# A change to a kernel

A Trainium2 kernel in Tile. Each change is traced through the code before it is run; then its result is given, and at the end why.

## The inputs

From the reference program:

~~~python
D_MODEL = 1024
BATCH = 1
SEQ = 512
DEPTH = 1
SSD_EXPAND = 2
D_INNER = SSD_EXPAND * D_MODEL
SSD_HEAD_DIM = 64
SSD_HEADS = D_INNER // SSD_HEAD_DIM
SSD_GROUPS = 4
SSD_HEADS_PER_GROUP = SSD_HEADS // SSD_GROUPS
D_STATE = 128
D_CONV = 5
SSD_CHUNK = 128
CONV_DIM = D_INNER + 2 * SSD_GROUPS * D_STATE
NORM_EPS = 1e-5
ATTN_HEAD_DIM = 64
DIL_PATTERNS = ((128, 1), (512, 4), (2048, 16))
N_PATTERNS = len(DIL_PATTERNS)
HEADS_PER_PATTERN = 4
ATTN_HEADS = N_PATTERNS * HEADS_PER_PATTERN
ATTN_WIDTH = ATTN_HEADS * ATTN_HEAD_DIM
ATTN_OUT_WIDTH = HEADS_PER_PATTERN * ATTN_HEAD_DIM
D_FF = 4 * D_MODEL
N_BRANCHES = 2
IN_SPLITS = (D_INNER, CONV_DIM, SSD_HEADS, SSD_HEADS, ATTN_WIDTH, ATTN_WIDTH, ATTN_WIDTH, N_BRANCHES * D_MODEL)
IN_COLS = sum(IN_SPLITS)
kernel_name = "hybrid_ssd_dilated_attn_gated_deepnorm"
_drawn_inputs = setup_inputs
def setup_inputs(seed: int = 0) -> dict:
    key = jax.random.key(seed)
    ks = jax.random.split(key, 24)
    beta = (8.0 * DEPTH) ** -0.25
    nrm = lambda k, shape: jax.random.normal(k, shape, dtype=jnp.float32)
    def dt_bias(k):
        dt = jnp.exp(jax.random.uniform(k, (SSD_HEADS,), minval=math.log(1e-3), maxval=math.log(1e-1)))
        return dt + jnp.log(-jnp.expm1(-dt))
    return {
        "x": nrm(ks[0], (BATCH, SEQ, D_MODEL)),
        "w_in": nrm(ks[1], (D_MODEL, IN_COLS)) * D_MODEL ** -0.5,
        "b_gate": 0.02 * nrm(ks[2], (N_BRANCHES * D_MODEL,)),
        "conv_w": nrm(ks[3], (D_CONV, CONV_DIM)) * D_CONV ** -0.5,
        "conv_b": 0.02 * nrm(ks[4], (CONV_DIM,)),
        "dt_bias_f": dt_bias(ks[5]),
        "dt_bias_b": dt_bias(ks[6]),
        "a_log_f": jnp.log(jax.random.uniform(ks[7], (SSD_HEADS,), minval=1.0, maxval=16.0)),
        "a_log_b": jnp.log(jax.random.uniform(ks[8], (SSD_HEADS,), minval=1.0, maxval=16.0)),
        "d_skip": 1.0 + 0.1 * nrm(ks[9], (SSD_HEADS,)),
        "ssd_norm_w": 1.0 + 0.1 * nrm(ks[10], (D_INNER,)),
        "w_proj_ssd": nrm(ks[11], (D_INNER, D_MODEL)) * D_INNER ** -0.5 * beta,
        "w_proj_attn": nrm(ks[12], (ATTN_OUT_WIDTH, D_MODEL)) * ATTN_OUT_WIDTH ** -0.5 * beta,
        "w_out": nrm(ks[13], (D_MODEL, D_MODEL)) * D_MODEL ** -0.5 * beta,
        "ln1_g": 1.0 + 0.1 * nrm(ks[14], (D_MODEL,)),
        "ln1_b": 0.02 * nrm(ks[15], (D_MODEL,)),
        "w_up": nrm(ks[16], (D_MODEL, D_FF)) * D_MODEL ** -0.5 * beta,
        "w_down": nrm(ks[17], (D_FF, D_MODEL)) * D_FF ** -0.5 * beta,
        "ln2_g": 1.0 + 0.1 * nrm(ks[18], (D_MODEL,)),
        "ln2_b": 0.02 * nrm(ks[19], (D_MODEL,)),
    }
def setup_inputs(seed=0):
    import zlib
    import numpy as np
    out = dict(_drawn_inputs(seed))
    spreads = {}
    factors = {'b_gate': 8.0,
     'conv_b': 8.0,
     'd_skip': 6.31,
     'ssd_norm_w': 3.61,
     'ln1_b': 2.86,
     'ln2_b': 2.859}
    for name, (base, spread) in spreads.items():
        noise = np.random.default_rng([zlib.crc32(name.encode()), seed]).standard_normal(out[name].shape)
        drawn = base * np.exp(spread * noise) if base else spread * noise
        out[name] = __import__('jax').numpy.asarray(drawn.astype(out[name].dtype))
    for name, factor in factors.items():
        out[name] = (out[name] * factor).astype(out[name].dtype)
    return out
~~~

## The kernel

This version passes the check below. Parts that the changes do not touch are left out, as marked.

~~~python
import math
from contextlib import ExitStack
import numpy as np
import concourse.bass as bass
import concourse.tile as tile
from concourse import mybir
from concourse._compat import with_exitstack
F32 = mybir.dt.float32
F32R = mybir.dt.float32r
AF = mybir.ActivationFunctionType
ALU = mybir.AluOpType
AX = mybir.AxisListType
P = 128
S = 512
D = 1024
KT = D // P
NCH = S // P
# ... lines 18 to 29 left out
PRIO = 100
TAIL = 4
VC = 416
QT = 1.36
QUOTA = [4, 4, 5, 15]
V_CW, V_CB, V_BG, V_DSK, V_NW = 0, 120, 144, 160, 176
def f32(ap):
    return ap.bitcast(F32)
@with_exitstack
def hybrid_layer_kernel(ctx: ExitStack, tc: tile.TileContext, t: dict, out: bass.AP):
    nc = tc.nc
    act, dve, pool, pe, dma = nc.scalar, nc.vector, nc.gpsimd, nc.tensor, nc.sync
    const = ctx.enter_context(tc.tile_pool(name="const", bufs=1))
    wp = ctx.enter_context(tc.tile_pool(name="wp", bufs=2))
    dram = ctx.enter_context(tc.tile_pool(name="dram", bufs=1, space=bass.MemoryType.DRAM))
    ident = const.tile([P, P], F32, name="ident")
# ... lines 46 to 48 left out
    dr_acr = dram.tile([64, S], F32, name="dr_acr")
    dr_ear = dram.tile([64, S], F32, name="dr_ear")
    dr_qk = dram.tile([12, P, S], F32, name="dr_qk")
    dr_v = dram.tile([S, 768], F32, name="dr_v")
    dr_gate = dram.tile([16, P, S], F32, name="dr_gate")
    dr_st = dram.tile([S, 8], F32, name="dr_st")
    dr_w0 = dram.tile([S, 4], F32, name="dr_w0")
    fillers = [("q", j) for j in range(6)] + [("k", j) for j in range(6)] + [("g", j) for j in range(16)]
    def col_tile(kind, j):
        base = {"z": 0, "x": 16, "B": 32, "C": 36, "q": 40, "k": 46, "g": 52}[kind]
        return t["w_in"][base + j]
    class Stream:
        def __init__(self):
            self.srcs, self.raw, self.hl, self.n, self.end = [], {}, {}, 0, None
        def add(self, ap, width=1024, hold=None):
            self.srcs.append((ap, width, hold))
        def load(self, i):
            if i < len(self.srcs) and i not in self.raw and (self.end is None or i < self.end):
                ap, width, hold = self.srcs[i]
                r = wp.tile([P, 1024], F32, name=f"wraw{i}", tag="wraw", bufs=3)
                self.raw[i] = r
# ... lines 70 to 76 stand in the diff
            if i < len(self.srcs) and i not in self.hl and (self.end is None or i < self.end):
                self.load(i)
                ap, width, hold = self.srcs[i]
                if hold and hold[0] not in held:
                    return
                r = self.raw[i]
                if hold:
                    h = held[hold[0]].tile([P, 1024], F32R, name=f"wh{i}", tag=f"h{hold[1]}", bufs=1)
                    l = held[hold[0]].tile([P, 1024], F32R, name=f"wl{i}", tag=f"l{hold[1]}", bufs=1)
                else:
# ... lines 87 to 104 stand in the diff
            self.prep(i)
            for j in range(i, i + 4):
                self.load(j)
            for j in range(i + 1, i + 1 + ahead):
                self.prep(j)
# ... lines 110 to 115 stand in the diff
        hl = [(sl(wh, k), rl) for k, (rh, rl) in enumerate(rs)]
        lh = [(sl(wl, k), rh) for k, (rh, rl) in enumerate(rs)]
        a, b = (hl, lh) if late == "w" else (lh, hl)
        seq = [p for pair in zip(hh, a) for p in pair] + b
        for n, (l, r) in enumerate(seq):
            ins = pe.matmul(ps, l, r, start=(first and n == 0), stop=(last and n == len(seq) - 1))
            if n % 6 == 5 and n < len(seq) - 1:
                last_mm[0] = ins
                yield QT
        last_mm[0] = ins
    def mm3(ps, ls, rs, first=True, last=True, check=True):
        n = len(ls)
        for i, ((lh, ll), (rh, rl)) in enumerate(zip(ls, rs)):
            pe.matmul(ps, lh, rh, start=(first and i == 0), stop=False, skip_group_check=not check)
            pe.matmul(ps, lh, rl, start=False, stop=False, skip_group_check=not check)
            ins = pe.matmul(ps, ll, rh, start=False, stop=(last and i == n - 1), skip_group_check=not check)
        return ins
    edge = ctx.enter_context(tc.tile_pool(name="edge", bufs=1, side="right"))
    edge.tile([P, 56], F32, name="edge")
    vq_ctx = ExitStack()
    vq = vq_ctx.enter_context(tc.tile_pool(name="vq", bufs=1, side="right"))
    ps_ctx = ExitStack()
    psp = ps_ctx.enter_context(tc.tile_pool(name="psp", bufs=2, space=bass.MemoryType.PSUM))
    def ps_tile(tag, name, bufs):
        return psp.tile([P, 512], F32, name=name, tag=tag, bufs=bufs)
    pa = ExitStack()
    cp = pa.enter_context(tc.tile_pool(name="cp", bufs=1))
    tri = cp.tile([P, 5, P], F32, name="tri")
    vec = cp.tile([P, 192], F32, name="vec")
    dtv = cp.tile([P, P], F32, name="dtv", tag="dtv", bufs=1)
    t_le, t_ge, t_gt, t_lt, ones = (tri[:, i, :] for i in range(5))
    xp = pa.enter_context(tc.tile_pool(name="xp", bufs=1))
    se = pa.enter_context(tc.tile_pool(name="se", bufs=2))
    class Work:
        late = None
        def tile(self, shape, dt, name, tag, bufs):
            home = se if tag in ("sq", "x", "acc", "B", "C") else self.late
            return home.tile(shape, dt, name=name, tag=tag, bufs=bufs)
    sp = Work()
    plan0 = [("B", 0), ("C", 0)] + [("x", j) for j in range(4)]
    mix = []
    nf = 0
    for g in range(GROUPS):
        conv = [] if g == 3 else [("B", g + 1), ("C", g + 1)] + [("x", 4 * g + 4 + j) for j in range(4)]
        light = [] if g else [("z", j) for j in range(4)]
        nz = [] if g == 3 else [("z", 4 * g + 4 + j) for j in range(4)]
        fl = fillers[nf:nf + QUOTA[g]]
        nf += QUOTA[g]
        while nz or fl:
            light += fl[:1] + nz[:1]
            fl, nz = fl[1:], nz[1:]
        seq, na, nb = [], len(light), len(conv)
        while light or conv:
            if light and (not conv or (na - len(light)) * (nb + 1) <= (nb - len(conv) + 1) * (na - 1)):
                seq.append(light.pop(0))
            else:
                seq.append(conv.pop(0))
        mix.append(seq)
    for k, j in plan0 + mix[0] + mix[1] + mix[2] + mix[3]:
        ws.add(col_tile(k, j))
    xh = [xp.tile([P, S], F32R, name=f"xh{k}") for k in range(KT)]
    xl = [xp.tile([P, S], F32R, name=f"xl{k}") for k in range(KT)]
    xs_hl = list(zip(xh, xl))
    warm = sp.tile([P, S], mybir.dt.bfloat16, name="warm", tag="sq", bufs=2)
    dve.memset(warm, 0.0)
    ps_w = ps_tile("tp", "ps_warm", 3)
# ... lines 182 to 230 stand in the diff
                for kind, ps, w in two:
                    pe.matmul(ps, w[wx][:, wk], xx[k], start=(k == 0 and n == 0), stop=(k == KT - 1 and n == 2))
        return two
    def v_dt_stage(two):
        LO, HI = slice(0, 256), slice(256, 512)
        a11, a12, a21, a22 = xr[:, 0:4, LO], xr[:, 4:8, LO], xr[:, 0:4, HI], xr[:, 4:8, HI]
# ... lines 237 to 274 stand in the diff
            for q in range(2):
                ps = chain[name][q][:, :VC]
                for k in range(4):
                    if p in straight:
                        k0, q0 = straight[p]
                        ts_ = slice((q0 + q) * P, (q0 + q + 1) * P)
# ... lines 281 to 319 stand in the diff
        dve.scalar_tensor_tensor(e, w1, -1.0, e, op0=ALU.add, op1=ALU.subtract)
        act.activation(w1, w1, AF.Ln)
        act.activation(d1, w1, AF.Exp, scale=-1.0)
        dve.tensor_mul(e, e, d1)
        dve.tensor_sub(w1, w1, e)
        dve.scalar_tensor_tensor(tok[:, :, 0:64], xb, 0.0, w1, op0=ALU.max, op1=ALU.add)
        dve.tensor_mul(tok[:, :, 64:128], tok[:, :, 0:64], na.unsqueeze(1).to_broadcast([P, NCH, 64]))
    def cumsum_stage():
        pc = ps_tile("tp", "ps_cum", 3)
        p4 = pc.rearrange("p (a c m) -> p a c m", a=2, c=NCH)
        af, ab = tok[:, :, 64:96], tok[:, :, 96:128]
        pe.matmul(p4[:, 0, :, 0:32], t_le, af, start=True, stop=True)
        pe.matmul(p4[:, 0, :, 32:64], t_ge, ab, start=True, stop=True)
        pe.matmul(p4[:, 1, :, 0:32], t_gt, af, start=True, stop=True)
        pe.matmul(p4[:, 1, :, 32:64], t_lt, ab, start=True, stop=True)
        act.copy(acr, p4[:, 0])
        act.activation(wdec, p4[:, 1], AF.Exp)
        dve.tensor_mul(wdec, wdec, tok[:, :, 0:64])
        pq = ps_tile("tp", "ps_tot", 3)
        pe.matmul(pq[:, :256].rearrange("p (c m) -> p c m", c=NCH), ones, tok[:, :, 64:128], start=True, stop=True)
        act.activation(etot.rearrange("p c m -> p (c m)"), pq[:, :256], AF.Exp)
        yield
        pr = ps_tile("tp", "ps_row", 3)
        for c in range(NCH):
            pe.transpose(pr[:64, c * P:(c + 1) * P], acr[:, c, :], ident)
        dve.tensor_scalar(acr[:, :, 32:64], acr[:, :, 32:64], -1.0, None, op0=ALU.mult)
        rows = sp.tile([64, S], F32, name="rows", tag="xw", bufs=1)
        act.copy(rows, pr[:64, :])
        dma.dma_start(dr_acr, rows)
        erows = sp.tile([64, S], F32, name="erows", tag="xwh", bufs=2)
        act.activation(erows, pr[:64, :], AF.Exp)
        dma.dma_start(dr_ear, erows)
    fm = {}
    def conv_silu(ps, ci, dst):
        w = lambda k: vec[:, V_CW + ci * 5 + k:V_CW + ci * 5 + k + 1]
        acc = sp.tile([P, S], F32, name=f"acc{ci}", tag="acc", bufs=2)
        act.activation(acc, ps, AF.Identity, bias=vec[:, V_CB + ci:V_CB + ci + 1], scale=w(2))
        for k, (o0, o1, i0, i1) in ((0, (2, S, 0, S - 2)), (1, (1, S, 0, S - 1)), (3, (0, S - 1, 1, S)), (4, (0, S - 2, 2, S))):
            dve.scalar_tensor_tensor(acc[:, o0:o1], ps[:, i0:i1], w(k), acc[:, o0:o1], op0=ALU.mult, op1=ALU.add)
        act.activation(dst, acc, AF.Tanh)
        dve.scalar_tensor_tensor(dst, dst, 1.0, acc, op0=ALU.add, op1=ALU.mult)
    def tile_task(kind, j):
        wh, wl = ws.get()
        ps = ps_tile("mm", f"ps_{kind}{j}", 3)
        yield from quarters(ps, wh, wl, xs_hl)
        evict(kind, j, ps)
        yield QT
    def evict(kind, j, ps):
        if kind == "x":
            dst = sp.tile([P, S], F32, name=f"x{j}", tag="x", bufs=8)
            conv_silu(ps, j, dst)
            fm["x", j] = dst
        elif kind in "BC":
            dst = sp.tile([P, S], F32, name=f"{kind}{j}", tag=kind, bufs=2)
            conv_silu(ps, (16 if kind == "B" else 20) + j, dst)
            fm[kind, j] = dst
        elif kind == "z":
            th = ys[j]
            act.activation(th, ps, AF.Tanh, scale=0.5)
            dve.scalar_tensor_tensor(th, th, 1.0, ps, op0=ALU.add, op1=ALU.mult)
        elif kind == "g":
            st = xp.tile([P, S], F32, name=f"g{j}", tag="stage", bufs=2)
            act.activation(st, ps, AF.Tanh, scale=0.5, bias=vec[:, V_BG + j:V_BG + j + 1])
            dma.dma_start(dr_gate[j], st)
        else:
            st = xp.tile([P, S], F32, name=f"{kind}{j}", tag="stage", bufs=2)
            sc = 0.125 if kind == "q" else 1.0
            if j < 2:
                act.activation(st, ps, AF.Copy, scale=sc)
            else:
                act.activation(st.rearrange("p (r i) -> p i r", r=4), ps.rearrange("p (i r) -> p i r", r=4), AF.Copy, scale=sc)
            dma.dma_start(dr_qk[{"q": 0, "k": 6}[kind] + j], st)
    last_mm = [None]
    def bg(seq):
        for k, j in seq:
            yield from tile_task(k, j)
    ch = lambda c: slice(c * P, (c + 1) * P)
# ... lines 397 to 400 left out
    def square_split(g):
        sqh = sp.tile([P, S], F32R, name=f"sqh{g}", tag="xw", bufs=1)
        sql = sp.tile([P, S], F32R, name=f"sql{g}", tag="G2", bufs=1)
        act.copy(sqh, tail[g])
        dve.tensor_sub(sql, tail[g], f32(sqh))
        if not onesr:
            onesr.append(cp.tile([P, P], F32R, name="onesr", tag="dtv", bufs=1))
            act.copy(onesr[0], ones)
        sq_hl[g] = sqh, sql
    def norm(g):
        ps = ps_tile("tp", f"ps_ms{g}", 3)
        for i, sq in enumerate(sq_hl.pop(g)):
            pe.matmul(ps, onesr[0], sq, start=(i == 0), stop=(i == 1))
        rr = sp.tile([P, S], F32, name=f"rr{g}", tag="sq", bufs=2)
        act.activation(rr, ps, AF.Ln, bias=epsv[:, 0:1], scale=1.0 / 512.0)
        act.activation(rr, rr, AF.Exp, scale=-0.5)
        for j in range(4 * g, 4 * g + 4):
            dve.scalar_tensor_tensor(ys[j], ys[j], vec[:, V_NW + j:V_NW + j + 1], rr, op0=ALU.mult, op1=ALU.mult)
    def y_out(ys_):
        pys = []
        for n, (g, pr, xt, ms, sqs) in enumerate(ys_):
            py = ps_tile(*(("y", f"ps_y{4 * g + pr}", 2) if n < 2 else ("tp", f"ps_y{4 * g + pr}", 3)))
            for c in range(NCH):
                for hh in range(2):
                    hs = slice((pr * 2 + hh) * HD, (pr * 2 + hh + 1) * HD)
                    pe.matmul(py[hh * HD:(hh + 1) * HD, ch(c)], xt[c][:, hs], ms[hh][:, ch(c)], start=True, stop=True)
            pys.append(py)
        for (g, pr, xt, ms, sqs), py in zip(ys_, pys):
            j = 4 * g + pr
            dve.tensor_add(fm["x", j], fm["x", j], py)
    def gate(ys_):
        for g, pr, xt, ms, sqs in ys_:
            j = 4 * g + pr
            dve.tensor_mul(ys[j], ys[j], fm["x", j])
            sq = sp.tile([P, S], F32, name=f"sq{j}", tag="sq", bufs=2)
# ... lines 436 to 438 left out
            sqs.append(sq)
# ... lines 440 to 449 left out
            be_of[j] = sp.tile([P, 2, S], F32, name=f"be{j}", tag="be", bufs=2)
            for hh in range(2):
                dma.dma_start(be_of[j][hh * HD:(hh + 1) * HD], dr_ear.rearrange("(d h) s -> h d s", d=2)[2 * j + hh:2 * j + hh + 1].to_broadcast([HD, 2, S]))
    def ssd(g):
        xs = [fm["x", 4 * g + j] for j in range(4)]
        B, C = fm["B", g], fm["C", g]
        ps = ps_tile("tp", f"ps_bt{g}", 3)
# ... lines 457 to 462 left out
        ps = ps_tile("tp", f"ps_cb{g}", 3)
# ... lines 464 to 475 left out
        for c0 in range(0, NCH, 2):
# ... lines 477 to 480 left out
            for ps, c in zip(pss, (c0, c0 + 1)):
                xtok = sp.tile([P, S], F32, name=f"xt{g}_{c}", tag="xt", bufs=4)
                act.copy(xtok, ps)
                xt.append(xtok)
            yield 2.0
        bc = lambda ap: ap.unsqueeze(2).to_broadcast([P, 8, HD])
# ... lines 487 to 489 left out
        def weigh(i, d, c):
            hs = slice(d * 32 + g * 8, d * 32 + g * 8 + 8)
            xw = sp.tile([P, S], F32, name=f"xw{g}_{d}_{c}", tag="xw", bufs=1)
            dve.tensor_mul(h3(xw), h3(xt[c]), bc(wdec[:, c, hs]))
            xwh = sp.tile([P, S], F32R, name=f"xwh{g}_{d}_{c}", tag="xwh", bufs=2)
            xwl = sp.tile([P, S], F32R, name=f"xwl{g}_{d}_{c}", tag="xwl", bufs=2)
            ins = act.copy(xwh, xw)
            dve.tensor_sub(xwl, xw, f32(xwh))
            xws.append((xwh, xwl))
            return ins
        weigh(*steps[0])
        ready = late[0]
        for n, (i, d, c) in enumerate(steps):
            hs = slice(d * 32 + g * 8, d * 32 + g * 8 + 8)
            if n < 5:
                ins = weigh(*steps[n + 1])
            yield 3.0
            ps = ps_tile("tp", f"ps_st{g}_{d}_{c}", 3)
            mm3(ps, [(bth[:, ch(c)], btl[:, ch(c)])], [xws[n]])
            nx = c + 1 if d == 0 else c - 1
            pv = sp.tile([P, S], F32, name=f"pv{g}_{d}_{nx}", tag="pv", bufs=6)
            if i == 0:
                act.copy(pv, ps)
            else:
                pool.tensor_mul(h3(pv), h3(prev[d, c]), bc(etot[:, c, hs]))
                with tc.high_priority(PRIO):
# ... lines 516 to 524 left out
        def head(pr, hh):
            h = g * 8 + pr * 2 + hh
            bf, bb = rows_of.pop((h, 0)), rows_of.pop((h, 1))
            U = sp.tile([P, S], F32, name=f"U{h}", tag="U", bufs=2)
            tag, bufs = (("G1", 4), ("G1", 4), ("xwh", 2), ("xwl", 2))[pr]
            G1 = sp.tile([P, S], F32, name=f"G1_{h}", tag=tag, bufs=bufs)
            for c in range(NCH):
                act.activation(U[:, ch(c)], bb[:, ch(c)], AF.Identity, bias=acr[:, c, 32 + h:33 + h])
            for c in range(NCH):
                dve.scalar_tensor_tensor(U[:, ch(c)], bf[:, ch(c)], acr[:, c, h:h + 1], U[:, ch(c)], op0=ALU.subtract, op1=ALU.min)
            load_rows(h + 2)
            act.activation(U, U, AF.Exp)
            for c in range(NCH):
                act.activation(G1[:, ch(c)], cb[0][:, c, :], AF.Copy, scale=tok[:, c, h:h + 1])
            if g == GROUPS - 1:
                for c in range(NCH):
                    dve.scalar_tensor_tensor(G1[:, ch(c)], cb[1][:, c, :], tok[:, c, 32 + h:33 + h], G1[:, ch(c)], op0=ALU.mult, op1=ALU.add)
            else:
                G2 = sp.tile([P, S], F32, name=f"G2_{h}", tag="G2", bufs=1)
                for c in range(NCH):
                    act.activation(G2[:, ch(c)], cb[1][:, c, :], AF.Copy, scale=tok[:, c, 32 + h:33 + h])
# ... lines 546 to 550 left out
        for pr in range(4):
# ... lines 552 to 556 left out
            be = be_of.pop(j)
            load_be(j + 1)
            po = [ps_tile("tp", f"ps_yo{j}_{d}", 3) for d in range(2)]
            for d in range(2):
                for c in range(1 - d, NCH - d):
# ... lines 562 to 566 left out
            dve.scalar_tensor_tensor(xs[pr], xs[pr], vec[:, V_DSK + j:V_DSK + j + 1], be[:, 0, :], op0=ALU.mult, op1=ALU.add)
            ms = []
            with tc.issue_after(ins.ins):
                ms.append(head(pr, 0))
# ... lines 571 to 575 left out
            ms.append(head(pr, 1))
            yield 7.0
            pend.append((g, pr, xt, ms, sqs))
        late[0] = pend
    def run(a, b, ta, tb):
        ua = ub = 0.0
        a, b = iter(a), iter(b)
        la = lb = True
        while la or lb:
            if la and (not lb or ua / ta <= ub / tb):
                try:
                    ua += next(a)
                except StopIteration:
                    la = False
            else:
                try:
                    ub += next(b)
                except StopIteration:
                    lb = False
    with tc.manual_schedule(engines={mybir.EngineType.PE}):
        v_dt_stage(first_tiles())
        vq_ctx.close()
        yp_ctx = ExitStack()
        yp = yp_ctx.enter_context(tc.tile_pool(name="yp", bufs=1, side="right", reuse_waits="tile"))
        ys = [yp.tile([P, S], F32, name=f"y{j}", tag="y", bufs=17) for j in range(16)]
        sp.late = pa.enter_context(tc.tile_pool(name="sp", bufs=2, reuse_waits="tile"))
        cums = cumsum_stage()
        for n, _ in enumerate(bg(plan0[3:])):
            if n in (3, 6):
                next(cums, None)
    with tc.manual_schedule(engines={mybir.EngineType.PE}):
        for g in range(GROUPS):
            rest = len(mix[g]) - (TAIL if g == 3 else 0)
            run(ssd(g), bg(mix[g][:rest]), 86.5 if g else 93.5, 4 * QT * rest)
        y_out(late[0])
        gate(late[0])
        for n, (k, j) in enumerate(mix[3][rest:]):
            for _ in tile_task(k, j):
                pass
            if n == 0:
                square_split(3)
            if n == 1:
                norm(3)
    pa.close()
    a_order = [(d, i) for i in range(2) for d in range(3)] + [(d, i) for d in range(3, 8) for i in range(2)]
    for n, (d, i) in enumerate(a_order):
        if n == 12:
            for q in range(2):
                ws.add(t["w_pa"][q], hold=("wb", q))
        ws.add(t["w_ps"][d, i])
        if n >= 12:
            ws.add(t["w_out"][n - 8], hold=("wo", n - 12))
    for k in range(4):
        ws.add(t["w_out"][k])
        if 0 < k <= NU:
            ws.add(t["w_up"][k - 1], hold=("wu", k - 1))
    mp = ExitStack()
    mx = mp.enter_context(tc.tile_pool(name="mx", bufs=1, reuse_waits="tile"))
# ... lines 634 to 641 left out
    for j in range(16):
        yl.append(yp.tile([P, S], F32R, name=f"yl{j}", tag="y", bufs=17))
        act.copy(yh[j], ys[j])
# ... lines 645 to 649 left out
    def attention():
# ... lines 651 to 656 left out
        def load_qk(n):
            dma.dma_start(qk[n][0], dr_qk[n])
            dma.dma_start(qk[n][1], dr_qk[6 + n])
# ... lines 660 to 666 left out
        b12 = ap.tile([P, 8, P], F32, name="b12")
        ptc = {(gg, jj): ap.tile([P, 4, P], F32, name=f"pt{gg}_{jj}") for gg in range(2) for jj in range(4)}
        tts = [ap.tile([P, 4, P], F32, name=f"tt{n}", tag="tt", bufs=3) for n in range(3)]
        st0 = ap.tile([P, NCH, 2, 4], F32, name="st0")
        stc = ap.tile([P, 2, 2, 4, 4], F32, name="stc")
        nm0 = ap.tile([P, NCH, 4], F32, name="nm0")
# ... lines 673 to 677 left out
        w0 = ap.tile([P, NCH, 4], F32, name="w0")
# ... lines 679 to 681 left out
        dma.dma_start(b0, t["bias0"])
        load_qk(1)
        dma.dma_start(b12, t["bias12"])
        kr = [(max(0, P * b - 64), min(S, P * b + 192)) for b in range(NCH)]
        yield 4.0
        def pair_tiles(n, name):
            tag, bufs = (("tp", 3), ("y", 2))[n]
            return [ps_tile(tag, f"{name}_{hh}", bufs) for hh in range(2)]
        for i in range(2):
            qf, kf = qk[i]
            for bp in range(2):
                pss = pair_tiles(bp, f"ps_s0_{i}{bp}")
                for bb in range(2):
# ... lines 695 to 697 left out
                    for hh in range(2):
                        pr = slice(hh * HD, (hh + 1) * HD)
                        pe.matmul(pss[hh][:, bb * 256 + o:bb * 256 + o + k1 - k0], qf[pr, b * P:(b + 1) * P], kf[pr, k0:k1], start=True, stop=True)
                for hh in range(2):
                    jj = 2 * i + hh
                    for bb in range(2):
# ... lines 704 to 708 left out
                        dve.reduce_max(st0[:, b, 0, jj:jj + 1], pt[:, :w], axis=AX.X)
                        nm = nm0[:, b, jj:jj + 1]
                        dve.tensor_scalar(nm, st0[:, b, 0, jj:jj + 1], -1.0, None, op0=ALU.mult)
                        act.activation(pt[:, :w], pt[:, :w], AF.Exp, bias=nm, accum_out=st0[:, b, 1, jj:jj + 1])
                yield 3.5
        dma.dma_start(vc, dr_v.rearrange("(i r) d -> i r d", r=4)[:, :, 0:512])
        dma.dma_start(v0[:, 1:4, :], dr_v[64:448, 512:768].rearrange("(c p) d -> p c d", p=P))
        dma.dma_start(v0[0:64, 0, :], dr_v[0:64, 512:768])
        dma.dma_start(v0[0:64, 4, :], dr_v[448:512, 512:768])
        dma.dma_start(dr_st.rearrange("(b p) m -> p b m", p=P), st0.rearrange("p b a j -> p b (a j)"))
# ... lines 719 to 837 left out
    def proj_a(d, i):
        wh, wl = ws.get()
        if i == 0:
            ps_a[d] = ps_tile("mm", f"ps_pa{d}", 3)
        ps = ps_a[d]
# ... lines 843 to 848 left out
    def proj_b(d):
        wh, wl = wb[d // 4]
# ... lines 851 to 853 left out
        ps = ps_tile("tp", f"ps_pb{d}", 3)
        mm3(ps, [(wh[:, (o + k) * P:(o + k + 1) * P], wl[:, (o + k) * P:(o + k + 1) * P]) for k in range(2)], list(zip(ath, atl)))
        dve.scalar_tensor_tensor(gb, gb, 1.0, ps, op0=ALU.add, op1=ALU.mult)
        dve.tensor_add(gb, gb, mixa[d])
        mixl.append(mx.tile([P, S], F32R, name=f"mixl{d}", tag="mix", bufs=9))
# ... lines 859 to 870 left out
    held["wb"] = wb_ctx.enter_context(tc.tile_pool(name="wbp", bufs=1, reuse_waits="tile"))
# ... lines 872 to 874 left out
        for _ in proj_a(d, i):
# ... lines 876 to 882 left out
    lp = ctx.enter_context(tc.tile_pool(name="lp", bufs=1, side="right", reuse_waits="tile"))
# ... lines 884 to 890 left out
    hf = hf_ctx.enter_context(tc.tile_pool(name="hf", bufs=1, side="right", reuse_waits="tile")).tile([P, KT, S], F32, name="hf")
# ... lines 892 to 898 left out
    def layer_norm_(r, g, eps, tag):
        st = lp.tile([P, 2, 6], F32, name=f"st{tag}", tag="bst", bufs=2)
# ... lines 901 to 910 left out
    ws.end = len(ws.srcs)
# ... lines 912 to 920 left out
    def out_mm(i, k, wh, wl):
        ts_ = slice(i * P, (i + 1) * P)
        for c in range(2):
            cs = slice(c * 512, (c + 1) * 512)
# ... lines 925 to 936 left out
    def out_tail(i):
# ... lines 938 to 941 left out
        for c in range(2):
            cs = slice(c * 512, (c + 1) * 512)
            dve.scalar_tensor_tensor(h1[i][:, cs], h1[i][:, cs], 2.0 * ALPHA, pso[i][c], op0=ALU.mult, op1=ALU.add)
        layer_norm(h1[i], g1, 0, f"a{i}")
    def h1_transpose(i):
        ts_ = slice(i * P, (i + 1) * P)
# ... lines 948 to 959 left out
        for _ in quarters(ps[:, ts_], wh, wl, [(h[:, ts_], l[:, ts_]) for h, l in ht_hl], "h"):
# ... lines 961 to 974 left out
    fp = ctx.enter_context(tc.tile_pool(name="fp", bufs=1, reuse_waits="tile"))
# ... lines 976 to 991 left out
    LO, HI = slice(0, 256), slice(256, 512)
# ... lines 993 to 1001 left out
    def act_sums():
        a11, a12, a21, a22 = hf[:, 0:4, LO], hf[:, 4:8, LO], hf[:, 0:4, HI], hf[:, 4:8, HI]
# ... lines 1004 to 1018 left out
            raw_w[n, j] = wp.tile([P, 1024], F32, name=f"pr{n}_{j}", tag="wraw", bufs=3)
# ... lines 1020 to 1022 left out
    def slot(name):
# ... lines 1024 to 1027 left out
            return [qp.tile([P, 1024], F32R, name=f"{name}{x}", tag=f"c{x}", bufs=2) for x in "hl"]
        s_ = slot_n[0] % 3
        slot_n[0] += 1
        if s_ < 2:
            return [wp.tile([P, 1024], F32R, name=f"{name}{x}", tag=f"w{x}", bufs=2) for x in "hl"]
        return [fp.tile([P, 1024], F32R, name=f"{name}{x}", tag=f"x{x}", bufs=1) for x in "hl"]
# ... lines 1034 to 1066 left out
    def qmul(ps, a, n, w, first):
        src, k0, cs = mov[a]
# ... lines 1069 to 1083 left out
    def up_seg(n, seg):
# ... lines 1085 to 1108 left out
        elif seg == 2:
            x, _, z, v5, v2 = px[n]
# ... lines 1111 to 1133 left out
    SEQ = [1, 5, 6, 3, 7, 2, 4]
    def acts(ch):
        return r2[ch, 0][:, :, LO], r2[ch, 1][:, :, LO], r2[ch, 0][:, :, HI], r2[ch, 1][:, :, HI]
    def operands(ch, p):
        a11, a12, a21, a22 = acts(ch)
        b11, b12, b21, b22 = [quarter.get((ch, x)) for x in ("B11", "B12", "B21", "B22")]
# ... lines 1140 to 1143 left out
    def sums(ch, p):
        a11, a12, a21, a22 = acts(ch)
        b11, b12, b21, b22 = [quarter.get((ch, x)) for x in ("B11", "B12", "B21", "B22")]
# ... lines 1147 to 1157 left out
        load = {3: "B11", 7: "B12", 2: "B22", 4: "B21"}.get(p)
        if load:
            load_quarter(ch + 1, load)
    def split(ch, p):
        a, w = operands(ch, p)
        ah = fp.tile([P, 4, 256], F32R, name=f"ah{ch}{p}", tag="ah", bufs=2)
        al = fp.tile([P, 4, 256], F32R, name=f"al{ch}{p}", tag="al", bufs=2)
# ... lines 1165 to 1169 left out
            l = qp.tile([P, 1024], F32R, name=f"cl{ch}{p}{j}", tag="cl", bufs=2)
# ... lines 1171 to 1174 left out
    def prepare(ch, n):
# ... lines 1176 to 1179 left out
        ops = split(ch, SEQ[n])
# ... lines 1181 to 1183 left out
    chain = {}
    OUTS = {1: ("X", (0, 0, 1)), 5: ("Z", (1, 1, 1)), 6: ("X", (0, 1, -1)), 3: ("Z", (0, 1, 1)), 7: ("X", (1, 1, -1)), 2: ("Z", (0, 0, 1)), 4: ("X", (1, 0, 1))}
    touched = set()
    def product(ch, p, ops):
        ah, al, wc = ops
        name, (rows, c, sign) = OUTS[p]
        first = p in (1, 5, 2)
        if first:
            chain[name] = [bank(n, f"ps_p{name}{ch}{p}_{n}") for n in BANKS[name]]
        pss = chain[name]
        for j in range(2):
            for q in range(2):
                ts_ = slice(q * P, (q + 1) * P)
                for kk in range(2):
                    ws_ = slice(kk * 512, kk * 512 + 512)
                    k = 2 * j + kk
                    mm3(pss[q], [(ah[:, k, ts_], al[:, k, ts_])], [(wc[j][0][:, ws_], wc[j][1][:, ws_])], first=(first and k == 0), last=(k == 3), check=first)
            if j == 0:
                yield
        op = ALU.add if sign > 0 else ALU.subtract
        for q, ps in enumerate(pss):
            h = h1[rows * 2 + q][:, c * 512:(c + 1) * 512]
            if (rows, c, q) in touched:
                dve.tensor_tensor(h, h, ps, op=op)
            else:
                touched.add((rows, c, q))
                dve.scalar_tensor_tensor(h, h, ALPHA, ps, op0=ALU.mult, op1=op)
# ... lines 1211 to 1223 left out
    with tc.manual_schedule(engines={mybir.EngineType.PE}):
# ... lines 1225 to 1238 left out
        ops = split(0, SEQ[0])
# ... lines 1240 to 1248 left out
    with tc.manual_schedule(engines={mybir.EngineType.PE}):
        for c in range(3):
            for q in range(4):
# ... lines 1252 to 1267 left out
                if q < 3:
                    ops = prepare(c, 2 * q + 1)
                pair_prep(n + 1, 0)
                up_seg(n, 2)
                if q < 3:
                    for _ in product(c, SEQ[2 * q + 1], ops):
                        pass
                    ops = prepare(c, 2 * q + 2)
                else:
# ... lines 1277 to 1282 left out
                    ops = prepare(c, 7)
# ... lines 1284 to 1289 left out
    def split_pair(n):
        i = DN_ORDER[n] - 4
        src = r2[3, i // 2][:, (i % 2) * 2:(i % 2) * 2 + 2, :]
        if n % 2:
            fh = fp.tile([P, 2, S], F32R, name=f"fh{n}", tag="ah", bufs=2)
            fl = fp.tile([P, 2, S], F32R, name=f"fl{n}", tag="al", bufs=2)
        else:
            hl = fp.tile([P, 4, S], F32R, name=f"fhl{n}", tag="r1", bufs=2)
# ... lines 1298 to 1301 left out
    def ln_half(i, c, mv):
        cs = slice(c * 512, (c + 1) * 512)
# ... lines 1304 to 1306 left out
    def down_mm(ps, i, n, w, q, width):
        ts_ = slice(i * P, (i + 1) * P)
# ... lines 1309 to 1338 left out
def _constants():
# ... lines 1340 to 1342 left out
    tri = np.stack([np.eye(P), le, ge, gt, lt, np.ones((P, P))], axis=1).astype(np.float32)
# ... lines 1344 to 1350 left out
    return tri, b0.astype(np.float32), np.concatenate([b1, b2], axis=1).astype(np.float32)
# ... lines 1352 to 1389 left out
~~~

## The check

Each version is built for the chip and then run in the instruction-level simulator with its race detector on. The run must end, and the outputs must be finite and agree with the reference within bounds. A version can fail by a data race, a semaphore race, a deadlock, NaN or inf, wrong values, a read of memory that it has not written, or a refusal by the build. The simulator fills memory that was never written with NaN and refuses most reads of bytes that still belong to an earlier tile. Tile gives a tile its slot at its first write; tiles of one tag take their slots in the order in which the code first writes them, while other ready work may be reordered; a deadlock over slots is found when the kernel is built. The race detector takes semaphore waits and drains, with what follows from them, as order. Queue order serves between TensorE's matmuls and transposes, except in the row-tile case below; on another engine it does not order a compute instruction's write after an earlier compute instruction's read, whatever the distance. It also counts as data races, when nothing orders them, two engines on one PSUM bank and 32-partition quadrant, reads included; two matmuls from different row tiles of one tiling mode into one bank and quadrant; and two Pool instructions in which different Q7 cores both read or both write the same 16 partitions, the cores being counted from each operand's start partition. A wait on an engine's compute instruction covers its earlier compute instructions. Most reads of SBUF or PSUM bytes last written under another tensor's name are refused, padding included.

## Change 1, to the kernel above

~~~diff
--- before.py
+++ after.py
@@ -70,7 +70,7 @@
                 if i > 1:
                     dma.dma_start(r[:, :width], ap)
                 else:
-                    (dma if i else act).dma_start(r[:, :512], ap[:, :512])
+                    act.dma_start(r[:, :512], ap[:, :512])
         def load_rest(self, i):
             dma.dma_start(self.raw[i][:, 512:], self.srcs[i][0][:, 512:])
         def prep(self, i):
@@ -87,18 +87,17 @@
                     h = wp.tile([P, 1024], F32R, name=f"wh{i}", tag="wh", bufs=2)
                     l = wp.tile([P, 1024], F32R, name=f"wl{i}", tag="wl", bufs=2)
                 with tc.high_priority(PRIO):
-                    if i > 1:
-                        act.copy(h[:, :width], r[:, :width])
-                        dve.tensor_sub(l[:, :width], r[:, :width], f32(h[:, :width]))
-                    else:
-                        if i:
-                            act.copy(h[:, :512], r[:, :512])
-                        else:
-                            dve.tensor_copy(h[:, :512], r[:, :512])
-                        self.second = act.copy(h[:, 512:width], r[:, 512:width])
-                        dve.tensor_sub(l[:, :512], r[:, :512], f32(h[:, :512]))
-                        dve.tensor_sub(l[:, 512:width], r[:, 512:width], f32(h[:, 512:width]))
+                    a = act.copy(h[:, :width], r[:, :width])
+                    v = dve.tensor_sub(l[:, :width], r[:, :width], f32(h[:, :width]))
+                if i < 4:
+                    pin("a", a)
+                    pin("v", v)
                 self.hl[i] = (h, l)
+        def halves(self, i):
+            h = wp.tile([P, 1024], F32R, name=f"wh{i}", tag="wh", bufs=2)
+            l = wp.tile([P, 1024], F32R, name=f"wl{i}", tag="wl", bufs=2)
+            self.hl[i] = (h, l)
+            return h, l, self.raw[i]
         def get(self, ahead=1):
             i = self.n
             self.n += 1
@@ -110,6 +109,18 @@
             return self.hl.pop(i)
     held = {}
     ws = Stream()
+    pinned = {}
+    def pin(key, ins):
+        if key in pinned:
+            tc.add_manual_dep(ins.ins, pinned[key], mybir.DependencyInfo(mybir.DependencyClass.NoSync, mybir.DependencyReason.DATA), reason="order")
+        pinned[key] = ins.ins.name
+        return ins
+    def on_act(fn, *args, **kw):
+        with tc.high_priority(PRIO):
+            return pin("a", fn(*args, **kw))
+    def on_dve(fn, *args, **kw):
+        with tc.high_priority(PRIO):
+            return pin("v", fn(*args, **kw))
     def quarters(ps, wh, wl, rs, late="w", first=True, last=True):
         sl = lambda w, k: w[:, k * P:(k + 1) * P]
         hh = [(sl(wh, k), rh) for k, (rh, rl) in enumerate(rs)]
@@ -182,49 +193,56 @@
     for _ in range(WARM):
         pe.matmul(ps_w, warm[:, :P], warm, start=True, stop=True)
     xr = vq.tile([P, KT, S], F32, name="xr")
-    for k in range(KT):
-        if k:
-            dma.dma_start(xr[:, k, :], t["xT"][:, k, :])
-        else:
-            dma.dma_start(xr[:, k, :256], t["xT"][:, k, :256])
-            dma.dma_start(xr[:, k, 256:], t["xT"][:, k, 256:])
-        if k == 0:
-            ws.load(0)
-            ws.load(1)
-        elif k == 3:
+    dma.dma_start(xr[:, 0, :256], t["xT"][:, 0, :256])
+    dma.dma_start(xr[:, 0, 256:], t["xT"][:, 0, 256:])
+    ws.load(0)
+    ws.load(1)
+    for k in range(1, KT):
+        if k == 4:
             ws.load_rest(0)
             ws.load_rest(1)
-    dma.dma_start(vec, t["vec"])
-    dma.dma_start(dtv, t["dtv"].to_broadcast([P, P]))
+        dma.dma_start(xr[:, k, :], t["xT"][:, k, :])
+    ws.load(2)
     wvq = {}
     for i, c in ((0, 0), (0, 1), (1, 1), (1, 0)):
         wvq[i, c] = vq.tile([P, 4, VC], F32, name=f"wv{i}{c}")
         dma.dma_start(wvq[i, c].rearrange("p k n -> p (k n)"), t["w_vd"][i, c])
         if i == c == 0:
-            ws.load(2)
-            dma.dma_start(tri, t["tri"][:, 1:6, :])
-            dma.dma_start(ident, t["tri"][:, 0, :])
-    def split_x(k):
-        if k < KT:
-            with tc.high_priority(PRIO):
-                for cs in ((slice(0, S),) if k else (slice(0, 256), slice(256, S))):
-                    act.copy(xh[k][:, cs], xr[:, k, cs])
-                dve.tensor_sub(xl[k], xr[:, k, :], f32(xh[k]))
-    dve.tensor_scalar(vec[:, V_CW:V_DSK], vec[:, V_CW:V_DSK], 0.5, None, op0=ALU.mult)
+            dma.dma_start(vec, t["vec"])
+    dma.dma_start(dtv, t["dtv"].to_broadcast([P, P]))
+    dma.dma_start(tri, t["tri"][:, 1:6, :])
+    dma.dma_start(ident, t["tri"][:, 0, :])
     tok = cp.tile([P, NCH, P], F32, name="tok")
     acr = cp.tile([P, NCH, 64], F32, name="acr")
     wdec = cp.tile([P, NCH, 64], F32, name="wdec")
     etot = cp.tile([P, NCH, 64], F32, name="etot")
     def first_tiles():
-        split_x(0)
-        ws.prep(0)
-        with tc.issue_after(ws.second.ins):
-            split_x(1)
-        two = []
-        for n, kind in enumerate("BC"):
-            two.append((kind, ps_tile("mm", f"ps_{kind}0", 3), ws.get(0)))
-        for k in range(2, KT):
-            split_x(k)
+        FH, SH = slice(0, 512), slice(512, 1024)
+        bh, bl, br = ws.halves(0)
+        ch_, cl, cr = ws.halves(1)
+        def x_sub(k):
+            on_dve(dve.tensor_sub, xl[k], xr[:, k, :], f32(xh[k]))
+        def low(l, r, h, cs):
+            on_dve(dve.tensor_sub, l[:, cs], r[:, cs], f32(h[:, cs]))
+        for cs in (slice(0, 256), slice(256, S)):
+            on_act(act.copy, xh[0][:, cs], xr[:, 0, cs])
+        on_act(act.copy, ch_[:, FH], cr[:, FH])
+        on_dve(dve.tensor_copy, bh[:, FH], br[:, FH])
+        x_sub(0)
+        low(bl, br, bh, FH)
+        low(cl, cr, ch_, FH)
+        for k in range(1, 4):
+            on_act(act.copy, xh[k], xr[:, k, :])
+            x_sub(k)
+        on_dve(dve.tensor_copy, bh[:, SH], br[:, SH])
+        on_act(act.copy, ch_[:, SH], cr[:, SH])
+        low(bl, br, bh, SH)
+        for k in range(4, KT):
+            on_act(act.copy, xh[k], xr[:, k, :])
+            x_sub(k)
+            if k == 4:
+                low(cl, cr, ch_, SH)
+        two = [(kind, ps_tile("mm", f"ps_{kind}0", 3), ws.get(0)) for kind in "BC"]
         for k in range(KT):
             wk = slice(k * P, (k + 1) * P)
             for n, (wx, xx) in enumerate(((0, xh), (0, xl), (1, xh))):
@@ -237,38 +255,28 @@
         b11, b12, b21, b22 = wvq[0, 0], wvq[0, 1], wvq[1, 0], wvq[1, 1]
         straight = {1: (0, 0), 2: (4, 0), 4: (4, 2)}
         w_of = {1: b11, 5: b11, 6: b11, 3: b22, 7: b12, 2: b21, 4: b11}
-        a_of = {5: a21, 6: a21, 3: a21, 7: a11}
+        a_of = {5: a21, 6: a21, 3: a12, 7: a11}
         outs = {1: ("X", 0, 0, 1.0), 5: ("Z", 1, 1, 1.0), 6: ("X", 0, 1, -1.0), 3: ("Z", 0, 1, 1.0), 7: ("X", 1, 1, -1.0), 2: ("Z", 0, 0, 1.0), 4: ("X", 1, 0, 1.0)}
-        order = [1, 5, 6, 3, 7, 2, 4]
-        chain = {"X": [], "Z": []}
-        xb = vq.tile([P, NCH, 64], F32, name="xb")
-        ops = {}
-        def v_prepare(p):
-            with tc.high_priority(PRIO):
-                h = vq.tile([P, 4, VC], F32R, name=f"vh{p}", tag="vh", bufs=2)
-                l = vq.tile([P, 4, VC], F32R, name=f"vl{p}", tag="vl", bufs=2)
-                sa = None
-                if p in a_of:
-                    sa = vq.tile([P, 2, 4, 256], F32R, name=f"vs{p}", tag="vs", bufs=2)
-                    act.copy(sa[:, 0], a_of[p])
-                    dve.tensor_sub(sa[:, 1], a_of[p], f32(sa[:, 0]))
-                act.copy(h, w_of[p])
-                dve.tensor_sub(l, w_of[p], f32(h))
-                if p == 1:
-                    dve.tensor_sub(a21, a21, a22)
-                    dve.tensor_add(b11, b11, b12)
-                elif p == 5:
-                    dve.tensor_sub(a21, a21, a11)
-                    dve.tensor_add(b11, b11, b22)
-                    pool.dma_start(b12, b22, accum_op=ALU.add)
-                elif p == 6:
-                    dve.scalar_tensor_tensor(a11, a21, -1.0, a22, op0=ALU.mult, op1=ALU.subtract)
-                    dve.tensor_add(a21, a12, a21)
-                    pool.dma_start(b11, b21, accum_op=ALU.add)
-            ops[p] = h, l, sa
-        def v_product(p):
-            h, l, sa = ops.pop(p)
-            name, row, col, sign = outs[p]
+        chain, wops, aops, vo = {}, {}, {}, {}
+        spare = [xr[:, 4 + n, LO].rearrange("p (c m) -> p c m", c=NCH) for n in range(4)]
+        xb = spare[3]
+        def w_high(p):
+            h = vq.tile([P, 4, VC], F32R, name=f"vh{p}", tag="vh", bufs=2)
+            l = vq.tile([P, 4, VC], F32R, name=f"vl{p}", tag="vl", bufs=2)
+            wops[p] = h, l
+            on_act(act.copy, h, w_of[p])
+        def w_low(p):
+            h, l = wops[p]
+            on_dve(dve.tensor_sub, l, w_of[p], f32(h))
+        def a_high(p):
+            sa = aops[p] = vq.tile([P, 2, 4, 256], F32R, name=f"vs{p}", tag="vs", bufs=3)
+            on_act(act.copy, sa[:, 0], a_of[p])
+        def a_low(p):
+            sa = aops[p]
+            on_dve(dve.tensor_sub, sa[:, 1], a_of[p], f32(sa[:, 0]))
+        def product(p):
+            h, l = wops[p]
+            name = outs[p][0]
             first = p in (1, 5, 2)
             if first:
                 chain[name] = [ps_tile(*(("tp", f"ps_v{name}{p}{q}", 3) if name == "X" else ("y", f"ps_v{name}{p}{q}", 2))) for q in range(2)]
@@ -281,39 +289,123 @@
                         ah, al = xh[k0 + k][:, ts_], xl[k0 + k][:, ts_]
                     else:
                         ts_ = slice(q * P, (q + 1) * P)
-                        ah, al = sa[:, 0, k, ts_], sa[:, 1, k, ts_]
+                        ah, al = aops[p][:, 0, k, ts_], aops[p][:, 1, k, ts_]
                     for n, (x_, w_) in enumerate(((ah, h), (al, h), (ah, l))):
                         pe.matmul(ps, x_, w_[:, k, :], start=(first and k == n == 0), stop=(k == 3 and n == 2), skip_group_check=not first)
-                i = row * 2 + q
-                st = vq.tile([P, VC], F32, name=f"vo{p}{q}", tag="vo", bufs=4)
-                act.activation(st, ps, AF.Copy, scale=sign)
-                dst = dr_v[i * P:(i + 1) * P, col * VC:min(768, (col + 1) * VC)]
-                src = st[:, :dst.shape[1]]
-                if p in (3, 7, 2):
-                    pool.dma_start(dst, src, accum_op=ALU.add)
+            vo[p] = vq.tile([P, 2, VC], F32, name=f"vo{p}", tag="vo", bufs=3)
+        def save(p, q):
+            name, row, col, sign = outs[p]
+            on_act(act.activation, vo[p][:, q, :], chain[name][q][:, :VC], AF.Copy, scale=sign)
+            if q:
+                n = min(768, (col + 1) * VC) - col * VC
+                dst = dr_v[row * 256:(row + 1) * 256, col * VC:col * VC + n].rearrange("(q p) n -> p q n", p=P)
+                if p in (6, 7, 2):
+                    pool.dma_start(dst, vo[p][:, :, :n], accum_op=ALU.add)
                 else:
-                    dma.dma_start(dst, src)
-                if col:
-                    if p in (5, 6):
-                        dve.tensor_add(xb[:, i, :], st[:, VC - 64:], dtv[:, 0:64])
-                    else:
-                        dve.tensor_add(xb[:, i, :], st[:, VC - 64:], xb[:, i, :])
-        v_prepare(1)
-        x0 = tile_task("x", 0)
-        next(x0)
-        v_prepare(5)
-        for kind, ps, w in two:
-            evict(kind, 0, ps)
-        for _ in x0:
+                    dma.dma_start(dst, vo[p][:, :, :n])
+        def dt_add(p):
+            row = outs[p][1]
+            part = xb[:, row * 2:row * 2 + 2, :]
+            other = part if p in (6, 7) else dtv[:, 0:64].unsqueeze(1).to_broadcast([P, 2, 64])
+            on_dve(dve.tensor_add, part, vo[p][:, :, VC - 64:], other)
+        def conv_part(kind, ps, ci):
+            dst = sp.tile([P, S], F32, name=f"{kind}0", tag=kind, bufs=8 if kind == "x" else 2)
+            fm[kind, 0] = dst
+            acc = sp.tile([P, S], F32, name=f"acc{ci}", tag="acc", bufs=2)
+            w = lambda k: vec[:, V_CW + ci * 5 + k:V_CW + ci * 5 + k + 1]
+            def start():
+                on_act(act.activation, acc, ps, AF.Identity, bias=vec[:, V_CB + ci:V_CB + ci + 1], scale=w(2))
+            def taps(lo, hi):
+                for k, (o0, o1, i0, i1) in ((0, (2, S, 0, S - 2)), (1, (1, S, 0, S - 1)), (3, (0, S - 1, 1, S)), (4, (0, S - 2, 2, S)))[lo:hi]:
+                    on_dve(dve.scalar_tensor_tensor, acc[:, o0:o1], ps[:, i0:i1], w(k), acc[:, o0:o1], op0=ALU.mult, op1=ALU.add)
+            def tanh():
+                on_act(act.activation, dst, acc, AF.Tanh)
+            def end():
+                on_dve(dve.scalar_tensor_tensor, dst, dst, 1.0, acc, op0=ALU.add, op1=ALU.mult)
+            return start, taps, tanh, end
+        x0 = vq.tile([P, 2, 4, 256], F32R, name="vs0", tag="vs", bufs=3)
+        x0h, x0l = [x0[:, n].rearrange("p k c -> p (k c)") for n in range(2)]
+        on_act(act.copy, x0h, ws.raw[2])
+        on_dve(dve.tensor_sub, a21, a21, a22)
+        on_dve(dve.tensor_sub, x0l, ws.raw[2], f32(x0h))
+        ws.hl[2] = x0h, x0l
+        wx = ws.get(0)
+        ps_x0 = ps_tile("mm", "ps_x0", 3)
+        for _ in quarters(ps_x0, *wx, xs_hl):
             pass
-        for n, p in enumerate(order):
-            v_product(p)
-            if n + 2 < 7:
-                v_prepare(order[n + 2])
-        na = vq.tile([P, 64], F32, name="na")
+        (b_start, b_taps, b_tanh, b_end), (c_start, c_taps, c_tanh, c_end) = [conv_part(kind, ps, 16 if kind == "B" else 20) for kind, ps, w in two]
+        w_high(1)
+        a_high(5)
+        w_low(1)
+        on_dve(dve.tensor_scalar, vec[:, V_CW:V_DSK], vec[:, V_CW:V_DSK], 0.5, None, op0=ALU.mult)
+        a_low(5)
+        b_start()
+        c_start()
+        on_dve(dve.tensor_add, b11, b11, b12)
+        on_dve(dve.tensor_sub, a21, a21, a11)
+        w_high(5)
+        w_low(5)
+        pool.dma_start(b11, b22, accum_op=ALU.add)
+        a_high(6)
+        pool.dma_start(b12, b22, accum_op=ALU.add)
+        on_dve(dve.tensor_add, a12, a12, a21)
+        product(1)
+        w_high(3)
+        a_high(3)
+        w_low(3)
+        a_low(3)
+        save(1, 0)
+        save(1, 1)
+        product(5)
+        a_low(6)
+        on_dve(dve.scalar_tensor_tensor, a11, a21, -1.0, a22, op0=ALU.mult, op1=ALU.subtract)
+        save(5, 0)
+        save(5, 1)
+        w_high(6)
+        a_high(7)
+        w_low(6)
+        pool.dma_start(b11, b21, accum_op=ALU.add)
+        a_low(7)
+        product(3)
+        w_high(7)
+        w_low(7)
+        save(3, 0)
+        save(3, 1)
+        product(6)
+        b_taps(0, 4)
+        save(6, 0)
+        save(6, 1)
+        w_high(2)
+        b_tanh()
+        w_low(2)
+        b_end()
+        product(7)
+        save(7, 0)
+        w_high(4)
+        c_taps(0, 3)
+        w_low(4)
+        save(7, 1)
+        c_taps(3, 4)
+        c_tanh()
+        x_start, x_taps, x_tanh, x_end = conv_part("x", ps_x0, 0)
+        x_start()
+        ws.prep(3)
+        for p in (5, 3, 6, 7):
+            dt_add(p)
+        c_end()
+        product(2)
+        save(2, 0)
+        save(2, 1)
+        x_taps(0, 4)
+        product(4)
+        x_tanh()
+        x_end()
+        save(4, 0)
+        save(4, 1)
+        na = xr[:, 4, 256:320]
         act.activation(na, dtv[:, 64:128], AF.Exp)
         dve.tensor_scalar(na, na, -1.0, None, op0=ALU.mult)
-        e, w1, d1 = [vq.tile([P, NCH, 64], F32, name="dt" + n) for n in ("e", "w1", "d1")]
+        e, w1, d1 = spare[:3]
         act.activation(e, xb, AF.Abs)
         act.activation(e, e, AF.Exp, scale=-1.0)
         dve.tensor_scalar(w1, e, 1.0, None, op0=ALU.add)
~~~

### Trace

1. Hunks in order.
 - `load` issues the first 512 columns of raw 0 and 1 from ScalarE's queue.
 - `prep` loses its `i > 1` split and pins the copy and subtract when `i < 4`. `halves` hands out wh/wl for tiles 0 and 1.
 - `pin`, `on_act` and `on_dve` chain ScalarE and VectorE instructions in written order with NoSync edges.
 - Input loads are reordered: `vec`, `dtv`, `tri`, `ident` move.
 - `first_tiles` writes the splits of tiles 0 and 1 and of x by hand.
 - `v_dt_stage`: product order becomes 1, 5, 3, 6, 7, 2, 4. `a_of[3]` becomes a12. vs gets 3 slots. vo becomes [P, 2, VC] with 3 slots. xb, e, w1, d1 and na become views of xr. The dt additions move into a late loop.

2. Do tiles 0 and 1 have all their bytes? `ws.load(0)` and `ws.load(1)` bring columns 0:512; `load_rest` brings 512: at k == 4. `bh`, `bl`, `ch_`, `cl` each get FH and SH writes: `low(bl, br, bh, FH)`, `low(cl, cr, ch_, FH)`, `low(bl, br, bh, SH)`, and `low(cl, cr, ch_, SH)` at k == 4. The last one precedes the matmuls in `two`. All halves are written.

3. Is the algebra kept? Write A21, B11 and so on for the loaded quarters.
 - Before `a_high(5)`: a21 = A21−A22. Then a21 −= a11 gives A21−A22−A11, which p = 6 splits.
 - `dve.tensor_add, a12, a12, a21` gives A12+A21−A22−A11, the operand that the old code put into a21 for p = 3. The new `3: a12` matches.
 - a11 = −a21−a22 = A11−A21 for p = 7, as before.
 - b11: B11 for p = 1, B11+B12 for 5, plus b22 for 6, plus b21 for 4. b12 becomes B12+b22 for 7; it is read by the b11 addition first, which stands earlier. All agree.

4. Does swapping 3 and 6 hurt the chains? X takes 1, 6, 7, 4 and Z takes 5, 3, then a fresh 2, the same relative orders as before. Block (0, 1) is now first written by 3, plainly, and then accumulated by 6; `if p in (6, 7, 2)` says so. Block (1, 1) is 5 then 7, (0, 0) is 1 then 2, (1, 0) is 4 alone. The DRAM accumulates have a base.

5. Are the xr views free when reused? xb is xr[:, 7, 0:256], inside a12. Its first write is `dt_add(5)`, behind `a_low(3)` on VectorE, and a_high(3) on ScalarE feeds that a_low. e, w1, d1 lie in a12 as well. na lies in a22, last read by the a11 update. Data order closes these; p = 2 uses xh and xl, not raw a12.

6. vh and vl, two slots: first writes 1, 5, 3, 6, 7, 2, 4. `w_high(3)` needs product(1), which precedes it on TensorE; `w_high(6)` needs product(5), likewise; w_high(7) needs product(3), w_high(2) product(6), w_high(4) product(7). The vector side for each is its own earlier w_low. No cycle there.
 vs, three slots: vs0, vs5, vs6, vs3, vs7. vs3 takes vs0's place after the x0 matmuls; vs7 takes vs5's after product(5). No cycle.

7. vo, three slots. The first writes are the `save(p, 0)` calls, in the order 1, 5, 3, 6, 7, 2, 4. Accessors of each vo[p]: two `act.activation` writes, one DMA, and for p in 5, 3, 6, 7 also the `dt_add(p)` read.
 - vo1, vo5, vo3 fill slots 0, 1, 2.
 - vo6 takes slot 0: vo1 has no dt_add, only saves and its DMA.
 - vo7, first written by `save(7, 0)`, needs one of vo6, vo5, vo3 released. All three have a dt_add still to come.

 Is a dt_add able to run before `save(7, 0)`? The loop `for p in (5, 3, 6, 7): dt_add(p)` stands after `save(7, 1)`, c_tanh, x_start and `ws.prep(3)`. If nothing tied it, VectorE could run dt_add(5) early. But `dt_add` goes through `on_dve`, so `pin("v", ...)` puts it behind every earlier pinned VectorE instruction.

8. Follow that chain backward. VectorE's pinned sequence there is w_low(2), b_end, c_taps(0, 3), w_low(4), c_taps(3, 4), the subtract of `ws.prep(3)` (pinned since 3 < 4), dt_add(5).
 - w_low(4) reads `f32(h)` written by w_high(4).
 - w_high(4) is `on_act(act.copy, h, w_of[p])`, pinned behind save(7, 0): the text reads `save(7, 0)`, `w_high(4)`, `c_taps(0, 3)`, `w_low(4)`.
 - save(7, 0) writes vo7 and needs a slot.
 - The slots belong to vo5, vo3, vo6, freed only after dt_add(5), dt_add(3), dt_add(6), all behind w_low(4).

 The loop is closed: save(7, 0) → w_high(4) → w_low(4) → dt_add(5) → release of vo5 → save(7, 0). prep(3) gives a second such loop: its ScalarE copy is pinned behind x_start, itself behind save(7, 1), and its subtract stands before dt_add(5).

9. Can the cycle be escaped? Could the slots number four? `tag="vo", bufs=3` is the only allocation of that tag in view. Could vo1 still be free for vo7? vo6 is first written earlier, by `save(6, 0)`, and takes it. Could priority reverse the pair? `tc.high_priority(PRIO)` does not remove a recorded edge. The dt_add reads vo itself, `vo[p][:, :, VC - 64:]`, so no copy frees the tile sooner. The old code added each st into xb straight after its activation, so no such span existed.

10. Remaining places. acc has two slots: x_start needs acc of B, whose last use b_end stands earlier on VectorE. PSUM "y": the two tiles of p = 2 reuse those of 5/3 after save(3, 1), which precedes product(2). "mm" holds B, C and x0 in three. The DMA accumulates into b11 and b12 come from Pool's queue, whose engine may issue accumulating DMAs, as the Trainium skill's DMA page states, and write SBUF tiles that later copies read by tracked dependency. Nothing else met earlier appears.

11. Weighing: the vo cycle holds on every schedule, since it is made of pinned order, one data dependency and slot release. The forecast is that the build finds a deadlock over the vo slots before any simulation, at the first write of vo7.

Verdict before the run: it deadlocks (chance of passing: 4 in 100).

### Result

The version deadlocked.

~~~text
DeadlockException: Deadlock detected!
Tile onesr_2100 (needed by I-2101, InstTensorCopy from kernel.py::500) is waiting for a slot of tag 'dtv' of pool 'cp' (bufs=1); all of that tag's slots are held by dtv_89.
Tile wraw6_594 (needed by I-595, InstDMACopy from kernel.py::71) is waiting for a slot of tag 'wraw' of pool 'wp' (bufs=3); all of that tag's slots are held by wraw3_190, wraw4_193, wraw5_247.
Tile vo7_470 (needed by I-471, InstActivation from kernel.py::120) is waiting for a slot of tag 'vo' of pool 'vq' (bufs=3); all of that tag's slots are held by vo3_400, vo5_362, vo6_432.
If the tiles on a line above must be live at the same time, raise bufs= for their tag or give some of them another tag.
  line 1478, in kernel: with tile.TileContext(nc) as tc:
~~~

## Trying a fix

Steps 7 to 9 found this fault: vo7_470, tag 'vo', bufs=3, waits on vo3_400, vo5_362 and vo6_432. One of these can be released by VectorE work pinned before `w_low(4)`. Moving `dt_add(5)` does it without a fourth slot's space.

~~~diff
--- before.py
+++ after.py
@@ -380,4 +380,5 @@
         w_low(2)
         b_end()
+        dt_add(5)
         product(7)
         save(7, 0)
@@ -391,5 +392,5 @@
         x_start()
         ws.prep(3)
-        for p in (5, 3, 6, 7):
+        for p in (3, 6, 7):
             dt_add(p)
         c_end()
~~~

`dt_add(5)` needs only `save(5, 1)`, `dtv` and the finished reads of a12, all earlier, so vo5 frees its slot for vo7. The remaining additions need no later save than 7 and free slots for vo2 and vo4. Block row 1 of xb still receives 5 before 7. The onesr and wraw6 waits should clear as consequences. No space is added; the risk is a race that the deadlock hid. Chance of passing: 82 in 100.

The patched version passed the check.

The run confirms that `dt_add(5)` before `w_low(4)` breaks the circle; nothing was run on a chip. The patch cures the fault and gives up part of the change's deferral: one addition leaves the late loop. "needs only `save(5, 1)`" is false: the VectorE pin also puts it behind `b_end()`, and so behind `w_high(2)` and product 6. Any place after `a_low(3)` and `save(5, 1)` but before `w_low(4)` fits the order too.

## Why change 1 failed

Two rules decide the case, and the code and the message show both at work: a tile's slot is released after its last accessor, and the pins keep each engine's written order. Before the change nothing pinned these instructions, and `vo` had four slots of one bank's result each. Each addition into xb stood in the same pass as its own activation, ahead of the next product's first write.

On a chip. The build stops while the instructions are being ordered, so no program exists and nothing reaches a chip.

The trace in hindsight. The forecast was right, by the true cause. Steps 7 and 8 decided it.

Step 9 has one false detail: "added each st into xb". The old code did so only under `if col:`, for products 5, 6, 3 and 7, four of seven. The conclusion stands, since those are the ones with a `dt_add`.

Step 9's claim that priority does not remove a recorded edge was an assumption about the builder, and the first result agrees with it. The simulator never ran the failing version. The patched version ran and passed, which bears out the conclusions of steps 2 to 6 and 10 on algebra, reads and slots, as the patch moves one addition alone. It also shows that the waits of onesr and wraw6 were consequences. The trace named no separate second fault; its prep(3) loop closes through the same wait for a vo slot.

To carry over. When a change pins engine order or defers a tile's accessors, list the tag's first writes against its slots. For each first write that must wait, check that at least one holder has no remaining accessor that depends on that write, whether through pins, data or slot waits. An accessor that merely stands later in the text is no fault.
